# A change to a kernel

A Trainium2 kernel in raw Bass. Each change is traced through the code before it is run; then its result is given, and at the end why.

## The inputs

From the reference program:

~~~python
D_MODEL = 1024
BATCH = 1
SEQ = 512
DEPTH = 1
D_MIX = D_MODEL
D_RG = D_MIX // 2
D_SC = D_MIX - D_RG
RG_HEADS = 8
RG_HEAD_DIM = D_RG // RG_HEADS
RG_CONV = 4
RG_C = 8.0
SC_GROUPS = 8
SC_CONV = 3
D_IN_PROJ = 2 * D_RG + 3 * D_SC
N_GROUPS = 4
EXPERTS_PER_GROUP = 8
N_EXPERTS = N_GROUPS * EXPERTS_PER_GROUP
TOP_K = 2
D_EXPERT = D_MODEL // 4
LN_EPS = 1e-5
DEEPNORM_ALPHA = (2 * DEPTH) ** 0.25
DEEPNORM_BETA = (8 * DEPTH) ** -0.25
kernel_name = "hymba_rglru_shortconv_hmoe_deepnorm"
_drawn_inputs = setup_inputs
def setup_inputs(seed: int = 0) -> dict:
    key = jax.random.key(seed)
    ks = jax.random.split(key, 24)
    f32 = jnp.float32
    nrm = lambda k, shape, scale: jax.random.normal(k, shape, f32) * scale
    x = jax.random.normal(ks[0], (BATCH, SEQ, D_MODEL), f32)
    w_in = nrm(ks[1], (D_MODEL, D_IN_PROJ), D_MODEL ** -0.5)
    rg_conv_w = nrm(ks[2], (RG_CONV, D_RG), RG_CONV ** -0.5)
    rg_conv_b = nrm(ks[3], (D_RG,), 0.02)
    rg_gate_a_w = nrm(ks[4], (RG_HEADS, RG_HEAD_DIM, RG_HEAD_DIM), RG_HEAD_DIM ** -0.5)
    rg_gate_a_b = nrm(ks[5], (D_RG,), 0.02)
    rg_gate_x_w = nrm(ks[6], (RG_HEADS, RG_HEAD_DIM, RG_HEAD_DIM), RG_HEAD_DIM ** -0.5)
    rg_gate_x_b = nrm(ks[7], (D_RG,), 0.02)
    u = jax.random.uniform(ks[8], (D_RG,), f32, 0.9, 0.999)
    sq = u ** (1.0 / RG_C)
    rg_lambda = jnp.log(sq) - jnp.log1p(-sq)
    sc_conv_w = nrm(ks[9], (SC_CONV, D_SC), SC_CONV ** -0.5)
    w_out = nrm(ks[10], (D_MIX, D_MODEL), D_MIX ** -0.5) * DEEPNORM_BETA
    ln1_g = 1.0 + nrm(ks[11], (D_MODEL,), 0.02)
    ln1_b = nrm(ks[12], (D_MODEL,), 0.02)
    router_group_w = nrm(ks[13], (D_MODEL, N_GROUPS), D_MODEL ** -0.5)
    router_group_b = nrm(ks[14], (N_GROUPS,), 0.01)
    router_expert_w = nrm(ks[15], (D_MODEL, N_EXPERTS), D_MODEL ** -0.5)
    router_expert_b = nrm(ks[16], (N_EXPERTS,), 0.01)
    exp_w_gate = nrm(ks[17], (N_EXPERTS, D_MODEL, D_EXPERT), D_MODEL ** -0.5)
    exp_w_up = nrm(ks[18], (N_EXPERTS, D_MODEL, D_EXPERT), D_MODEL ** -0.5)
    exp_w_down = nrm(ks[19], (N_EXPERTS, D_EXPERT, D_MODEL), D_EXPERT ** -0.5) * DEEPNORM_BETA
    ln2_g = 1.0 + nrm(ks[20], (D_MODEL,), 0.02)
    ln2_b = nrm(ks[21], (D_MODEL,), 0.02)
    return {"x": x, "w_in": w_in, "rg_conv_w": rg_conv_w, "rg_conv_b": rg_conv_b,
            "rg_gate_a_w": rg_gate_a_w, "rg_gate_a_b": rg_gate_a_b,
            "rg_gate_x_w": rg_gate_x_w, "rg_gate_x_b": rg_gate_x_b,
            "rg_lambda": rg_lambda, "sc_conv_w": sc_conv_w, "w_out": w_out,
            "ln1_g": ln1_g, "ln1_b": ln1_b,
            "router_group_w": router_group_w, "router_group_b": router_group_b,
            "router_expert_w": router_expert_w, "router_expert_b": router_expert_b,
            "exp_w_gate": exp_w_gate, "exp_w_up": exp_w_up, "exp_w_down": exp_w_down,
            "ln2_g": ln2_g, "ln2_b": ln2_b}
def setup_inputs(seed=0):
    import zlib
    import numpy as np
    out = dict(_drawn_inputs(seed))
    spreads = {}
    factors = {'rg_gate_a_b': 36.758,
     'rg_gate_x_b': 35.302,
     'router_group_b': 18.269,
     'router_expert_b': 8.0,
     'ln2_g': 8.72,
     'ln2_b': 8.116}
    for name, (base, spread) in spreads.items():
        noise = np.random.default_rng([zlib.crc32(name.encode()), seed]).standard_normal(out[name].shape)
        drawn = base * np.exp(spread * noise) if base else spread * noise
        out[name] = __import__('jax').numpy.asarray(drawn.astype(out[name].dtype))
    for name, factor in factors.items():
        out[name] = (out[name] * factor).astype(out[name].dtype)
    return out
~~~

## The kernel

This version passes the check below. Parts that the changes do not touch are left out, as marked.

~~~python
from contextlib import ExitStack
import concourse.bass as bass
from concourse import mybir
F32 = mybir.dt.float32
F32R = mybir.dt.float32r
BF16 = mybir.dt.bfloat16
U32 = mybir.dt.uint32
I32 = mybir.dt.int32
ALU = mybir.AluOpType
ACT = mybir.ActivationFunctionType
AX = mybir.AxisListType.X
# ... lines 12 to 18 stand in the diff
ALPHA = 2.0 ** 0.25
FAR = 1e30
RNE = 12582912.0
# ... lines 22 to 27 left out
):
    _, T, D = x.shape
    RG_TAPS, D_RG = rg_conv_w.shape
    SC_TAPS, D_SC = sc_conv_w.shape
    N_GROUPS = router_group_w.shape[1]
    N_EXP, _, F = exp_w_gate.shape
    PER_GROUP = N_EXP // N_GROUPS
    NR = N_GROUPS + N_EXP
    TT = T // P
    KT = D // P
    CT = D_RG // P
    H = D // 2
    CHUNK = 2048
# ... lines 41 to 44 left out
    HL = 3
    PER_BLOCK = D_RG // WCOLS
    MAX_OVER = TOP_K * T // BLOCK
    ITEMS = N_EXP + MAX_OVER
    assert T == 512 and D == 1024 and D_RG == D_SC == 512 and F == 256 and N_OUT == 4
    PARAMS = RG_TAPS + 4 + SC_TAPS
    P_RGW, P_RGB, P_AB, P_XB, P_LAM, P_SCW = 0, RG_TAPS, RG_TAPS + 1, RG_TAPS + 2, RG_TAPS + 3, RG_TAPS + 4
    with ExitStack() as ctx:
        base = -(-nc.sbuf_base // 64) * 64
        place = [base]
        def at(name, shape, dt, offset):
            return nc.alloc_sbuf_tensor_at(name, shape, dt, offset=offset)
        def sb(name, shape, dt=F32):
            n = 4 if dt != BF16 else 2
            for s in shape[1:]:
                n *= s
# ... lines 61 to 69 stand in the diff
        par = sb("par", [P, CT, PARAMS])
        c8 = sb("c8", [P, CT])
        nc8 = sb("nc8", [P, CT])
        sp = sb("sp", [P, 6, CT])
        wr = sb("wr", [P, KT, NR])
# ... lines 75 to 99 left out
        y_rows = sb("y_rows", [P, ITEMS], U32)
# ... lines 101 to 110 left out
        vexp = sb("vexp", [P, TT])
        wsum = sb("wsum", [P, TT])
        weight = sb("weight", [P, TOP_K, TT])
        iota_f = sb("iota_f", [P, 160])
        down4, down32 = iota_f[:, 0:N_GROUPS], iota_f[:, 4:4 + N_EXP]
        up_slot = iota_f[:, 36:36 + BLOCK]
# ... lines 117 to 129 stand in the diff
        assert place[0] - shared_y >= 8192
        ring = place[0]
# ... lines 132 to 137 stand in the diff
        xT_hi = at("xT_hi", [P, KT, T], F32R, ring)
        xT_lo = at("xT_lo", [P, KT, T], F32R, ring + 16384)
        chan = ring + 32768
        PAD = RG_TAPS - 1
        rg_pad = [at(f"rg_pad{j}", [P, PAD + T], F32, chan + 2080 * j) for j in range(CT)]
        assert 2080 * CT <= 8320
# ... lines 144 to 157 left out
        w_hi = [at(f"w_hi{b}", [P, CHUNK], F32R, ring + (3 + b) * SLOT) for b in range(HL)]
        w_lo = [at(f"w_lo{b}", [P, CHUNK], F32R, ring + (3 + b) * SLOT + 8192) for b in range(HL)]
        y_at = [ring + (3 + s) * SLOT + 16384 + 4096 * h for s in range(3) for h in range(2)] + [shared_y, shared_y + 4096]
        y_hi = [at(f"y_hi{k}", [P, T], F32R, y_at[k]) for k in range(KT)]
        y_lo = [at(f"y_lo{k}", [P, T], F32R, y_at[k] + 2048) for k in range(KT)]
        par_rows = at("par_rows", [PARAMS, D_RG], F32, shared)
        iota_i = at("iota_i", [P, 160], I32, y_at[5])
        tanh3 = at("tanh3", [P, T], F32, y_at[6])
# ... lines 166 to 173 stand in the diff
        over_cmp = at("over_cmp", [1, MAX_OVER, N_EXP], F32, spare + 6144)
        prod = at("prod", [P, TOP_K, TT, N_EXP], F32, spare + 8192)
        chosen = at("chosen", [P, TOP_K, TT, N_EXP], F32, spare + 9216)
        masked = at("masked", [P, TT, N_EXP], F32, spare + 10240)
        masked2 = at("masked2", [P, TT, N_EXP], F32, spare + 10752)
        ekey = at("ekey", [P, TT, N_EXP], F32, spare + 11264)
        table = at("table", [P, ITEMS], F32, spare + 11776)
        table_x = at("table_x", [P, ITEMS], F32, spare + 12032)
        empty = at("empty", [P, ITEMS], F32, spare + 12288)
        h1_rows = nc.dram_tensor("h1_rows", (2 * T, H), F32, kind="Internal").ap()
        y_pairs = nc.dram_tensor("y_pairs", (2 * TOP_K * T, H), F32, kind="Internal").ap()
        psum = [ctx.enter_context(nc.psum_tensor(f"bank{b}", [P, 512], F32)) for b in range(8)]
        def sem(name):
# ... lines 187 to 199 stand in the diff
        const_pool = sem("const_pool")
        const_done = sem("const_done")
        pads_zero = sem("pads_zero")
        par_turned = sem("par_turned")
        par_ready = sem("par_ready")
        x_turned = sem("x_turned")
        xT_hi_ready = sem("xT_hi_ready")
        xT_lo_ready = sem("xT_lo_ready")
        w_hi_ready = sem("w_hi_ready")
        w_lo_ready = sem("w_lo_ready")
# ... lines 210 to 231 left out
        h1_ready = sem("h1_ready")
        h1_stored = sem("h1_stored")
        h1_turned = sem("h1_turned")
# ... lines 235 to 239 left out
        hot_ready = sem("hot_ready")
        table_summed = sem("table_summed")
# ... lines 242 to 253 stand in the diff
        xTg_ready = sem("xTg_ready")
        gu_summed = sem("gu_summed")
# ... lines 256 to 258 left out
        hidT_ready = sem("hidT_ready")
        dn_summed = sem("dn_summed")
# ... lines 261 to 272 stand in the diff
        out_rows = out.rearrange("a t d -> (a t) d")
        row = lambda v: v.rearrange("(a n) -> a n", a=1)
# ... lines 275 to 281 left out
        def static(i):
            return isinstance(i, int)
        def gu_of(w, e):
            w = w[e:e + 1] if static(e) else w[bass.ds(e, 1)]
            return w.rearrange("a (h p j) f -> p (a h) (j f)", h=2, p=P)
        def dn_of(e):
            w = exp_w_down[e:e + 1] if static(e) else exp_w_down[bass.ds(e, 1)]
# ... lines 289 to 320 stand in the diff
                k = KT if c < N_IN else KT // 2
                sp_.dma_start(raw[c % 2][:, :].rearrange("p (k n) -> p k n", k=k),
                              w_in_chunk(c) if c < N_IN else w_out_chunk(c)).then_inc(raw_in[c % 2], 16)
            def load_gu(e, s, done):
                sp_.dma_start(gu_place(s, 0), gu_of(exp_w_gate, e)).then_inc(done, 16)
                sp_.dma_start(gu_place(s, 1), gu_of(exp_w_up, e)).then_inc(done, 16)
            def load_dn(e, s, done):
                sp_.dma_start(wdn[s][:, :, :].rearrange("p j d -> p (j d)"), dn_of(e)).then_inc(done, 16)
            sp_.wait_ge(chunk_used, N_IN)
            sp_.wait_ge(y_lo_ready, KT)
            for s in range(3):
                load_gu(s, s, gu_in[s])
                load_dn(s, s, dn_in[s])
            early = (N_CHUNKS - 3) % HL
            sp_.wait_ge(chunk_used, N_CHUNKS - 2)
            load_gu(3 + early, 3 + early, gu_in[3 + early])
            sp_.wait_ge(mixed, 2 * TT)
            for s in range(3, RING):
# ... lines 339 to 377 stand in the diff
                               base=0, pattern=[[-1, P]], channel_multiplier=1).then_inc(ident_done, 1)
            for w, dst in ((rg_gate_a_w, wga), (rg_gate_x_w, wgx)):
# ... lines 380 to 400 left out
            pool.dma_start(ln_g[:, :], row(ln1_g).to_broadcast([P, D])).then_inc(ln1_in, 16)
            pool.dma_start(ln_b[:, :], row(ln1_b).to_broadcast([P, D])).then_inc(ln1_in, 16)
            pool.dma_start(wr[:, :, 0:N_GROUPS], router_group_w.rearrange("(k p) n -> p k n", p=P)).then_inc(router_in, 16)
            pool.dma_start(wr[:, :, N_GROUPS:NR], router_expert_w.rearrange("(k p) n -> p k n", p=P)).then_inc(router_in, 16)
            pool.dma_start(rbias[:, 0:N_GROUPS], row(router_group_b).to_broadcast([P, N_GROUPS])).then_inc(router_in, 16)
            pool.dma_start(rbias[:, N_GROUPS:NR], row(router_expert_b).to_broadcast([P, N_EXP])).then_inc(router_in, 16)
            pool.wait_ge(y_ready, CT)
            for j in range(CT):
                pool.memset(sc_pad[j][:, 0:SC_TAPS - 1], 0.0).then_inc(pads_zero, 1)
            for t in range(TT):
                pool.wait_ge(h1_ready, t + 1)
                pool.dma_start(h1_rows[2 * t * P:2 * (t + 1) * P, :].rearrange("(p a) h -> p (a h)", a=2), xres[:, t, :]).then_inc(h1_stored, 16)
# ... lines 413 to 418 left out
            pool.wait_ge(xg_zero, RING // 2)
            pool.wait_ge(rows_ready, 1)
            pool.wait_ge(h1_stored, 16 * TT)
# ... lines 422 to 425 left out
            def scatter(b, rows):
                pool.indirect_dma_start(out=y_pairs, out_offset=bass.IndirectOffsetOnAxis(ap=rows, axis=0),
                                        in_=ys[b][:, :], in_offset=None,
                                        bounds_check=2 * TOP_K * T - 1, oob_is_err=False).then_inc(y_scattered[b], 16)
            for i in range(RING):
                if i == RING // 2:
                    for b in range(RING // 2, RING):
# ... lines 433 to 446 stand in the diff
                pool.tensor_tensor(held[:, :], held[:, :], held[:, :], ALU.mult).then_inc(pool_chain, 1)
                pool.tensor_copy(x_row_now[:, :], x_rows[:, bass.ds(i, 1)]).then_inc(pool_chain, 1)
                pool.tensor_copy(y_row_now[:, :], y_rows[:, bass.ds(i, 1)]).then_inc(pool_chain, 1)
# ... lines 450 to 452 left out
                gather(0, x_row_now[:, :])
                pool.wait_ge(pool_chain, n + 5)
# ... lines 455 to 473 stand in the diff
                    act.activation(dst[2 * (c % 2) + n], psum[(2 * c + n) % 4][:, :], func).then_inc(act_evacuated, 1)
# ... lines 475 to 481 stand in the diff
            act.wait_ge(lam_abs, 1)
            act.activation(sp[:, 1, :], sp[:, 0, :], ACT.Exp, scale=-1.0).then_inc(lam_exp, 1)
            pad_dst = [t[:, PAD:PAD + T] for t in rg_pad]
            for s in range(N_CHUNKS - 2):
                split_hi(s + 2)
# ... lines 487 to 490 left out
                if s == 4:
                    for j in range(CT):
                        act.wait_ge(gates_summed, j + 1)
                        act.activation(gr[j][:, :], psum[4 + 2 * (j % 2)][:, :], ACT.Sigmoid, bias=par[:, j, P_AB:P_AB + 1]).then_inc(gates_ready, 1)
                        act.activation(gi[j][:, :], psum[5 + 2 * (j % 2)][:, :], ACT.Sigmoid, bias=par[:, j, P_XB:P_XB + 1]).then_inc(gates_ready, 1)
# ... lines 496 to 499 left out
                if s in (5, 6):
                    act.wait_ge(xc_ready, CT)
                    evacuate(s - 1, ACT.Copy, [t[:, :] for t in sc_c])
                if s == 5:
                    act.wait_ge(c8_ready, 1)
                    for j in range(CT):
                        act.wait_ge(gates_ready, 2 * j + 1)
                        act.activation(th[j], gr[j][:, :], ACT.Tanh, scale=nc8[:, j:j + 1]).then_inc(act_chain, 1)
                        act.wait_ge(act_chain, j + 1)
                        act.activation(gr[j][:, :], gr[j][:, :], ACT.Exp, scale=c8[:, j:j + 1]).then_inc(decay_in, 1)
# ... lines 510 to 515 left out
            def copy_h1T(t):
                for n in range(2):
                    act.wait_ge(h1_turned, 2 * t + n + 1)
                    if t >= 2:
                        act.wait_ge(logits_summed, t - 1)
                    act.activation(h1T[t % 2][:, 4 * n:4 * n + 4, :], psum[4 + 2 * (t % 2) + n][:, :], ACT.Copy).then_inc(h1T_ready, 1)
            for t in range(TT):
# ... lines 523 to 525 left out
                act.activation(xres[:, t, :], xres[:, t, :], ACT.Identity, bias=shift[:, t:t + 1], scale=rstd[:, t:t + 1]).then_inc(normed, 1)
                if t >= 1:
                    copy_h1T(t - 1)
            copy_h1T(TT - 1)
# ... lines 530 to 538 stand in the diff
                act.activation(gated[b][:, :], psum[2 + b][0:BLOCK, 0:F], ACT.Silu).then_inc(gated_ready, 1)
            def copy_y(i, b, yb, scattered):
                act.wait_ge(dn_summed, i + 1)
# ... lines 542 to 559 stand in the diff
                act.activation(pair_y[t][1][:, :], pair_y[t][1][:, :], ACT.Identity, bias=shift[:, t:t + 1], scale=rstd[:, t:t + 1]).then_inc(normed2, 1)
# ... lines 561 to 576 stand in the diff
                pe.matmul(dst, a_hi, b_hi, start=start, stop=False)
                pe.matmul(dst, a_hi, b_lo, start=False, stop=False)
                return pe.matmul(dst, a_lo, b_hi, start=False, stop=stop)
            for c in range(N_IN):
                hi, lo = (w[c % HL][:, :].rearrange("p (k n) -> p k n", k=KT) for w in (w_hi, w_lo))
                pe.wait_ge(w_hi_ready, c + 1)
                pe.wait_ge(w_lo_ready, c + 1)
                for n in range(2):
                    if c < 2:
                        pe.wait_ge(xT_lo_ready, 2 * c + n + 1)
# ... lines 587 to 591 left out
                    for k in range(KT):
                        if c == 0 and n == 0:
                            pe.wait_ge(xT_hi_ready, k + 1)
                            pe.wait_ge(xT_lo_ready, k + 1)
                        mm = products(bank[:, :], hi[:, k, n * P:(n + 1) * P], lo[:, k, n * P:(n + 1) * P],
                                      xT_hi[:, k, :], xT_lo[:, k, :], k == 0, k == KT - 1)
# ... lines 598 to 603 stand in the diff
                        pe.wait_ge(xc_ready, j + 1)
                        if j >= 2:
                            pe.wait_ge(gates_ready, 2 * (j - 2) + 2)
                        for w, bank in ((wga, psum[4 + 2 * (j % 2)]), (wgx, psum[5 + 2 * (j % 2)])):
                            for q in range(2):
                                h = slice(64 * q, 64 * q + 64)
                                mm = pe.matmul(bank[h, :], w[h, j, :], conv[j][h, :], start=True, stop=True)
                        mm.then_inc(gates_summed, 1)
            def out_products(c, t, first, last):
# ... lines 613 to 615 left out
                for k in range(4):
                    y = slice(t * P, (t + 1) * P)
                    mm = products(bank[:, :], y_hi[4 * kh + k][:, y], y_lo[4 * kh + k][:, y], hi[:, k, :], lo[:, k, :],
                                  first and k == 0, last and k == 3)
                return mm
            for c in (N_IN, N_IN + 1):
                pe.wait_ge(w_hi_ready, c + 1)
                pe.wait_ge(w_lo_ready, c + 1)
                kh = (c - N_IN) % 2
                pe.wait_ge(y_hi_ready, CT * (kh + 1))
                pe.wait_ge(y_lo_ready, CT * (kh + 1))
                for t in range(TT):
                    mm = out_products(c, t, kh == 0, kh == 1)
                    if kh == 1:
                        mm.then_inc(mixed, 1)
# ... lines 631 to 637 left out
            def turn_h1(t):
# ... lines 639 to 641 left out
                for n in range(2):
                    for k in range(4):
                        mm = pe.transpose(psum[4 + 2 * (t % 2) + n][:, k * P:(k + 1) * P], xres[:, t, (4 * n + k) * P:(4 * n + k + 1) * P], ident[:, :])
                    mm.then_inc(h1_turned, 1)
            def router(t):
# ... lines 647 to 649 left out
                for k in range(KT):
                    mm = pe.matmul(psum[t][:, 0:NR], h1T[t % 2][:, k, :], wr[:, k, :], start=k == 0, stop=k == KT - 1)
# ... lines 652 to 665 left out
            for t in range(TT + 1):
                dst = psum[0][:, t * N_EXP:(t + 1) * N_EXP]
                for q in range(min(t, TT)):
                    mm = pe.matmul(dst, ones[:, :], chosen_b[:, q, :], start=q == 0, stop=t == TT and q == TT - 1)
                if t < TT:
                    mm = pe.matmul(dst, tri[:, :], chosen_b[:, t, :], start=t == 0, stop=True)
            mm.then_inc(counted, 1)
            pe.wait_ge(hot_ready, 2)
            for n in range(TOP_K * TT):
                mm = pe.matmul(psum[1][:, 0:ITEMS], hot_slot[:, n, :], hot_item[:, n, :], start=n == 0, stop=n == TOP_K * TT - 1)
            mm.then_inc(table_summed, 1)
            def turn_x(i, b, g, lag, gathered):
                pe.wait_ge(x_gathered[g], gathered)
                wait_free(pe, xTg_ready, i, lag)
                for j in range(4):
                    rows = xg[g][:, :].rearrange("p (m j) -> p j m", j=4)[:, j, :]
                    mm = pe.transpose(psum[b][:, j * P:(j + 1) * P], rows, ident[:, :])
                mm.then_inc(xg_turned, 1)
            def gate_up(i, s, b, lag, loads):
                pe.wait_ge(gu_in[s], 32 * loads)
                pe.wait_ge(xTg_ready, i + 1)
                wait_free(pe, hid_ready, i, lag)
                for k in range(KT):
                    h, j = divmod(k, 4)
                    for which in range(2):
                        mm = pe.matmul(psum[2 + b][BLOCK * which:BLOCK * which + BLOCK, 0:F],
                                       xTg[b][:, j, h * BLOCK:(h + 1) * BLOCK], wgu[s][:, which, k, :],
                                       start=k == 0, stop=k == KT - 1)
                mm.then_inc(gu_summed, 1)
            def turn_hid(i, b, lag):
                pe.wait_ge(hid_ready, i + 1)
                wait_free(pe, hidT_ready, i, lag)
                for j in range(2):
                    cols = hid[b][:, :].rearrange("p (m j) -> p j m", j=2)[:, j, :]
                    mm = pe.transpose(psum[4 + b][:, j * P:(j + 1) * P], cols, ident[:, :])
                mm.then_inc(hid_turned, 1)
            def down(i, s, b, lag, loads):
                pe.wait_ge(dn_in[s], 16 * loads)
                pe.wait_ge(hidT_ready, i + 1)
                wait_free(pe, y_copied, i, lag)
                for j in range(2):
                    for n in range(2):
# ... lines 708 to 726 stand in the diff
            overflow(pe, pe_over)
        @block.vector
        def _(dve_):
            v = dve_
            chain = [0]
            def link(ins):
# ... lines 733 to 750 stand in the diff
            link(v.reciprocal(tmp, tmp))
            link(v.tensor_tensor(q, e, tmp, ALU.mult))
            link(v.tensor_tensor(q2, q, q, ALU.mult))
            link(v.tensor_scalar(ser, q2, 1.0 / (2 * LOG_TERMS + 1), None, ALU.mult))
            for n in range(LOG_TERMS - 1, 0, -1):
                link(v.scalar_tensor_tensor(out=ser, in0=ser, scalar=1.0 / (2 * n + 1), in1=q2, op0=ALU.add, op1=ALU.mult))
# ... lines 757 to 761 left out
            def taps(dst, src, j, first, n, bias, done=None):
# ... lines 763 to 767 left out
                for i in range(n - 1):
                    ins = v.scalar_tensor_tensor(out=dst, in0=src(i), scalar=w(i), in1=dst, op0=ALU.mult, op1=ALU.add)
                    if i == n - 2 and done is not None:
                        ins.then_inc(done, 1)
# ... lines 772 to 825 left out
            def residual(n):
                h, t = divmod(n, TT)
                part = xres[:, t, h * H:(h + 1) * H]
# ... lines 829 to 904 left out
            v.tensor_tensor(hot_slot[:, :, :].rearrange("p n (h s) -> p n h s", h=2),
                            up_slot.unsqueeze(1).unsqueeze(1).to_broadcast([P, NP, 2, BLOCK]),
                            slot[:, :].unsqueeze(2).unsqueeze(3).to_broadcast([P, NP, 2, BLOCK]), ALU.is_equal).then_inc(hot_ready, 1)
            link(v.tensor_tensor(hot_item[:, :, :], up_item.unsqueeze(1).to_broadcast([P, NP, ITEMS]),
                                 item[:, :].unsqueeze(2).to_broadcast([P, NP, ITEMS]), ALU.is_equal))
            v.tensor_tensor(hot_item[:, :, :], hot_item[:, :, :], pair1.unsqueeze(2).to_broadcast([P, NP, ITEMS]), ALU.mult).then_inc(hot_ready, 1)
# ... lines 911 to 920 left out
            link(v.tensor_tensor(x_rows[:, :], table_x[:, :], table[:, :], ALU.add))
            v.tensor_copy(y_rows[:, :], table[:, :]).then_inc(rows_ready, 1)
            v.wait_ge(gexp_ready, 2)
            link(v.tensor_reduce(gsum[:, :], gexp[:, :, :], AX, ALU.add))
# ... lines 925 to 931 stand in the diff
                v.tensor_copy(xTg[b][:, :, :], psum[b][:, :].rearrange("p (j m) -> p j m", j=4)).then_inc(xTg_ready, 1)
            def make_hid(i, b, lag):
                v.wait_ge(gated_ready, i + 1)
                wait_free(v, hid_turned, i, lag)
                v.tensor_tensor(hid[b][0:BLOCK, :], gated[b][:, :], psum[2 + b][BLOCK:2 * BLOCK, 0:F], ALU.mult).then_inc(hid_ready, 1)
            def copy_hidT(i, b, lag):
# ... lines 938 to 948 stand in the diff
            def dve_over(j):
                i = j + N_EXP
                copy_xT(i, 0, 1)
# ... lines 952 to 977 stand in the diff
def kernel(**inputs):
    import numpy as _np
# ... lines 980 to 984 left out
    for name in _INS:
        a = _np.ascontiguousarray(inputs[name])
        arrays[f"in_{name}"] = a
        args.append(nc.dram_tensor(f"in_{name}", a.shape, _mybir.dt.from_np(a.dtype), kind="ExternalInput").ap())
    shape = tuple(inputs["x"].shape)
    args.append(nc.dram_tensor("out_0", shape, _mybir.dt.float32, kind="ExternalOutput").ap())
# ... lines 991 to 993 left out
~~~

## The check

Each version is built for the chip and then run in the instruction-level simulator with its race detector on. The run must end, and the outputs must be finite and agree with the reference within bounds. A version can fail by a data race, a semaphore race, a deadlock, NaN or inf, wrong values, a read of memory that it has not written, or a refusal by the build. The simulator fills memory that was never written with NaN and refuses most reads of bytes that still belong to an earlier tile.

## Change 1, to the kernel above

~~~diff
--- before.py
+++ after.py
@@ -12,7 +12,7 @@
 P = 128
 BLOCK = 64
 RING = 6
-YBUFS = 3
+FIRST = RING + 1
 TOP_K = 2
 RG_C = 8.0
 LN_EPS = 1e-5
@@ -61,9 +61,6 @@
             t = at(name, shape, dt, place[0])
             place[0] += -(-n // 32) * 32
             return t
-        xres = sb("xres", [P, TT, D])
-        ln_g = sb("ln_g", [P, D])
-        ln_b = sb("ln_b", [P, D])
         ident = sb("ident", [P, P])
         tri = sb("tri", [P, P], BF16)
         ones = sb("ones", [P, P], BF16)
@@ -117,13 +114,18 @@
         pair1 = iota_f[:, 100:100 + TOP_K * TT]
         half = iota_f[:, 108:109]
         up_item = iota_f[:, 112:160]
+        first_place = place[0]
+        xres = sb("xres", [P, TT, D])
+        ln_g = sb("ln_g", [P, D])
+        ln_b = sb("ln_b", [P, D])
+        wgu_first = at("wgu_first", [P, 2, KT, F], F32, first_place)
+        wdn_first = at("wdn_first", [P, 2, D], F32, first_place + 16384)
         shared = place[0]
         xTg = [sb(f"xTg{b}", [P, 4, P]) for b in range(2)]
         gated = [sb(f"gated{b}", [BLOCK, F]) for b in range(2)]
         hid = [sb(f"hid{b}", [P, F]) for b in range(2)]
         hidT = [sb(f"hidT{b}", [P, 2, BLOCK]) for b in range(2)]
-        ys = [sb(f"ys{b}", [P, H]) for b in range(YBUFS)]
-        place[0] = max(place[0], shared + 16384)
+        ys = [sb(f"ys{b}", [P, H]) for b in range(4)]
         gelu_g = at("gelu_g", [P, CT, T], F32, shared)
         h1T = [at(f"h1T{b}", [P, KT, P], F32, shared + 4096 * b) for b in range(2)]
         shared_y = shared + 8192
@@ -132,6 +134,8 @@
         SLOT = 24576
         wgu = [at(f"wgu{s}", [P, 2, KT, F], F32, ring + s * SLOT) for s in range(RING)]
         wdn = [at(f"wdn{s}", [P, 2, D], F32, ring + s * SLOT + 16384) for s in range(RING)]
+        wgu.append(wgu_first)
+        wdn.append(wdn_first)
         spare = ring + RING * SLOT
         assert spare + 16384 <= nc.sbuf_usable_end, (spare, nc.sbuf_usable_end)
         raw = [at(f"raw{b}", [P, CHUNK], F32, spare + 8192 * b) for b in range(2)]
@@ -166,8 +170,12 @@
         wga = at("wga", [P, CT, 64], F32, y_at[7])
         wgx = at("wgx", [P, CT, 64], F32, y_at[7] + 2048)
         th = [tanhs[:, j, :] for j in range(3)] + [tanh3[:, :]]
+        h1 = at("h1", [P, TT, D], F32, ring + SLOT)
+        ln2g = at("ln2g", [P, D], F32, ring + SLOT + 16384)
+        ln2b = at("ln2b", [P, D], F32, ring + SLOT + 20480)
         pair_y = [[at(f"pair_y{k}_{t}", [P, D], F32, ring + 2 * SLOT + 4096 * (TOP_K * t + k)) for k in range(TOP_K)] for t in range(TT)]
         xg = [at(f"xg{b}", [P, H], F32, spare + 2048 * b) for b in range(RING)]
+        ys += [at(f"ys{b}", [P, H], F32, spare + 2048 * (RING + b - 4)) for b in range(4, RING)]
         assert 4096 + 4 * TOP_K * TT * ITEMS <= RING // 2 * 2048
         hot_slot = at("hot_slot", [P, TOP_K * TT, P], F32, spare)
         hot_item = at("hot_item", [P, TOP_K * TT, ITEMS], F32, spare + 4096)
@@ -187,13 +195,13 @@
             return ctx.enter_context(nc.semaphore(name))
         params_in = sem("params_in")
         gates_in = sem("gates_in")
-        x_in = [sem(f"x_in{t}") for t in range(TT)]
+        x_in = [sem(f"x_in{h}") for h in range(2)]
         raw_in = [sem(f"raw_in{b}") for b in range(2)]
         ln1_in = sem("ln1_in")
         ln2_in = sem("ln2_in")
         router_in = sem("router_in")
-        gu_in = [sem(f"gu_in{s}") for s in range(RING)]
-        dn_in = [sem(f"dn_in{s}") for s in range(RING)]
+        gu_in = [sem(f"gu_in{s}") for s in range(RING + 1)]
+        dn_in = [sem(f"dn_in{s}") for s in range(RING + 1)]
         over_gu_in = sem("over_gu_in")
         over_dn_in = sem("over_dn_in")
         ident_done = sem("ident_done")
@@ -242,12 +250,13 @@
         rows_ready = sem("rows_ready")
         gdiff_ready = sem("gdiff_ready")
         gexp_ready = sem("gexp_ready")
+        weights_ready = sem("weights_ready")
         dve = sem("dve_chain")
         act_chain = sem("act_chain")
         xg_zero = sem("xg_zero")
         hid_zero = sem("hid_zero")
         x_gathered = [sem(f"x_gathered{b}") for b in range(RING)]
-        y_scattered = [sem(f"y_scattered{b}") for b in range(YBUFS)]
+        y_scattered = [sem(f"y_scattered{b}") for b in range(RING)]
         over_x = sem("over_x")
         over_y = sem("over_y")
         xg_turned = sem("xg_turned")
@@ -261,12 +270,14 @@
         y_copied = sem("y_copied")
         pool_chain = sem("pool_chain")
         pairs_in = [sem(f"pairs_in{t}") for t in range(TT)]
-        h1_scaled = sem("h1_scaled")
+        h1_in = sem("h1_in")
+        first_scaled = sem("first_scaled")
         var2_ready = sem("var2_ready")
         dev2_ready = sem("dev2_ready")
         moments2_ready = sem("moments2_ready")
         normed2 = sem("normed2")
         out_ready = sem("out_ready")
+        out_ready_pool = sem("out_ready_pool")
         out_scaled = sem("out_scaled")
         out_stored = sem("out_stored")
         x_rows_dram = x.rearrange("a t d -> (a t) d")
@@ -289,32 +300,40 @@
             return w.rearrange("a (p j) d -> p (a j d)", p=P)
         def gu_place(s, which):
             return wgu[s][:, which, :, :].rearrange("p (h j) f -> p h (j f)", h=2)
+        def slot_of(q):
+            return q if q < FIRST else (q - 1) % RING
+        def loads_of(q, r):
+            return r + (1 if q < FIRST else (q - 1) // RING + 1)
         def rounds(engine, body):
-            for u in range(RING):
-                body(u, u, 0)
-            with engine.Fori(1, N_EXP // RING) as r:
+            head, turns = FIRST + 1, (N_EXP - 1 - (FIRST + 1)) // RING
+            for q in range(head):
+                body(q, 0)
+            with engine.Fori(0, turns) as r:
                 for u in range(RING):
-                    body(r * RING + u, u, r)
-            for u in range(N_EXP % RING):
-                body(N_EXP // RING * RING + u, u, N_EXP // RING)
+                    body(head + u, r)
+            for q in range(head + turns * RING, N_EXP):
+                body(q, 0)
         def overflow(engine, body):
             n = engine.value_load(n_over[0:1, 0:1], min_val=0, max_val=MAX_OVER)
             with engine.If(n > 0):
                 with engine.Fori(0, n) as j:
                     body(j)
-        def before(i, u, r, n):
-            return 16 * (i // n) if static(i) else r * (16 * (RING // n)) + 16 * (u // n)
-        def mains(b, n):
-            return 16 * len(range(b, N_EXP, n))
+        def before(q, r):
+            return r * 16 + 16 * (q // RING) if not static(r) else 16 * (r + q // RING)
+        def mains(b):
+            return 16 * len(range(b, N_EXP, RING))
         def wait_free(eng, done, i, lag):
             if not static(i) or i >= lag:
                 eng.wait_ge(done, i + 1 - lag)
         block = ctx.enter_context(nc.Block())
         @block.sync
         def _(sp_):
-            for t in range(TT):
-                sp_.dma_start(xres[:, t, :], x_rows_dram[t * P:(t + 1) * P, :]).then_inc(x_in[t], 16)
+            def load_x(h):
+                sp_.dma_start(xres[:, :, h * H:(h + 1) * H], x_rows_dram[:, h * H:(h + 1) * H].rearrange("(t p) d -> p t d", p=P)).then_inc(x_in[h], 16)
             for c in range(N_CHUNKS):
+                if c == 1:
+                    load_x(0)
+                    load_x(1)
                 if c >= 2:
                     sp_.wait_ge(w_hi_ready, c - 1)
                     sp_.wait_ge(w_lo_ready, c - 1)
@@ -339,39 +358,54 @@
                 if s != 3 + early:
                     load_gu(s, s, gu_in[s])
                 load_dn(s, s, dn_in[s])
-            def refill(i, u):
-                sp_.wait_ge(gu_summed, i - RING + 1)
-                load_gu(i, u, gu_in[u])
-                sp_.wait_ge(dn_summed, i - RING + 1)
-                load_dn(i, u, dn_in[u])
-            with sp_.Fori(1, N_EXP // RING) as r:
+            sp_.wait_ge(h1_ready, TT)
+            sp_.wait_ge(h1_turned, 2 * TT)
+            sp_.wait_ge(h1_stored, 16 * TT)
+            load_gu(RING, RING, gu_in[RING])
+            load_dn(RING, RING, dn_in[RING])
+            def refill(q, r):
+                i = q + r * RING
+                done = i - RING + (0 if static(r) and q < FIRST + RING else 1)
+                s = slot_of(q)
+                sp_.wait_ge(gu_summed, done)
+                load_gu(i, s, gu_in[s])
+                sp_.wait_ge(dn_summed, done)
+                load_dn(i, s, dn_in[s])
+            for q in range(FIRST, FIRST + RING):
+                refill(q, 0)
+            with sp_.Fori(0, (N_EXP - FIRST - RING) // RING) as r:
                 for u in range(RING):
-                    refill(r * RING + u, u)
-            for u in range(N_EXP % RING):
-                refill(N_EXP // RING * RING + u, u)
+                    refill(FIRST + RING + u, r)
+            for q in range(N_EXP - (N_EXP - FIRST) % RING, N_EXP):
+                refill(q, 0)
+            last_of_1 = max(q for q in range(N_EXP) if slot_of(q) == 1)
+            sp_.wait_ge(dn_summed, last_of_1 + 1)
+            sp_.dma_start(h1[:, :, :].rearrange("p t (a h) -> p t a h", a=2),
+                          h1_rows.rearrange("(t p a) h -> p t a h", p=P, a=2)).then_inc(h1_in, 16)
+            sp_.dma_start(ln2g[:, :], row(ln2_g).to_broadcast([P, D])).then_inc(ln2_in, 16)
+            sp_.dma_start(ln2b[:, :], row(ln2_b).to_broadcast([P, D])).then_inc(ln2_in, 16)
             def load_over(j):
                 e = sp_.value_load(over_exp_i[0:1, bass.ds(j, 1)], min_val=0, max_val=N_EXP - 1)
                 sp_.wait_ge(dn_summed, j + N_EXP)
                 load_gu(e, 0, gu_in[0])
                 load_dn(e, 0, dn_in[0])
             overflow(sp_, load_over)
-            for b in range(1, YBUFS):
-                sp_.wait_ge(y_scattered[b], mains(b, YBUFS))
+            for b in range(1, RING):
+                sp_.wait_ge(y_scattered[b], mains(b))
             n = sp_.value_load(n_over[0:1, 0:1], min_val=0, max_val=MAX_OVER)
-            sp_.wait_ge(y_scattered[0], 16 * n + mains(0, YBUFS))
+            sp_.wait_ge(y_scattered[0], 16 * n + mains(0))
             for t in range(TT):
                 for k in range(TOP_K):
                     src = y_pairs[2 * (k * T + t * P):2 * (k * T + (t + 1) * P), :]
                     sp_.dma_start(pair_y[t][k][:, :], src.rearrange("(p a) h -> p (a h)", a=2)).then_inc(pairs_in[t], 16)
             for t in range(TT):
-                sp_.wait_ge(out_ready, t + 1)
+                if t == TT - 1:
+                    sp_.wait_ge(out_ready, 1)
+                sp_.wait_ge(out_ready_pool, t + 1)
                 sp_.dma_start(out_rows[t * P:(t + 1) * P, :], pair_y[t][1][:, :]).then_inc(out_stored, 16)
             sp_.wait_ge(out_stored, 16 * TT)
         @block.gpsimd
         def _(pool):
-            for n, v in enumerate((rg_conv_w, row(rg_conv_b), row(rg_gate_a_b), row(rg_gate_x_b), row(rg_lambda), sc_conv_w)):
-                at_row = (P_RGW, P_RGB, P_AB, P_XB, P_LAM, P_SCW)[n]
-                pool.dma_start(par_rows[at_row:at_row + v.shape[0], :], v).then_inc(params_in, 16)
             pool.memset(ident[:, :], 0.0).then_inc(ident_done, 1)
             pool.wait_ge(ident_done, 1)
             pool.affine_select(out=ident[:, :], in_=ident[:, :], compare_op=ALU.not_equal, fill=1.0,
@@ -433,14 +467,12 @@
                         pool.memset(xg[b][:, :], 0.0).then_inc(xg_zero, 1)
                     pool.wait_ge(xg_zero, RING)
                 gather(i, x_rows[:, i:i + 1])
-            pool.dma_start(ln_g[:, :], row(ln2_g).to_broadcast([P, D])).then_inc(ln2_in, 16)
-            pool.dma_start(ln_b[:, :], row(ln2_b).to_broadcast([P, D])).then_inc(ln2_in, 16)
             for i in range(N_EXP):
                 if i + RING < N_EXP:
                     pool.wait_ge(xg_turned, i + 1)
                     gather(i % RING, x_rows[:, i + RING:i + RING + 1])
                 pool.wait_ge(y_copied, i + 1)
-                scatter(i % YBUFS, y_rows[:, i:i + 1])
+                scatter(i % RING, y_rows[:, i:i + 1])
             def over_rows(j):
                 i, n = j + N_EXP, j * 5
                 pool.wait_ge(pool_chain, n + 1)
@@ -455,19 +487,31 @@
                 pool.wait_ge(y_copied, i + 1)
                 pool.tensor_tensor(held[:, :], held[:, :], held[:, :], ALU.mult).then_inc(pool_chain, 1)
                 scatter(0, y_row_now[:, :])
-                pool.wait_ge(y_scattered[0], 16 * j + 16 + mains(0, YBUFS))
+                pool.wait_ge(y_scattered[0], 16 * j + 16 + mains(0))
                 pool.wait_ge(pool_chain, n + 6)
             overflow(pool, over_rows)
+            pool.wait_ge(ln2_in, 32)
+            for t in range(TT):
+                z = pair_y[t][1][:, H if t == TT - 1 else 0:D]
+                part = slice(H if t == TT - 1 else 0, D)
+                pool.wait_ge(normed2, t + 1)
+                pool.tensor_tensor(z, z, ln2g[:, part], ALU.mult).then_inc(out_scaled, 1)
+                pool.wait_ge(out_scaled, t + 1)
+                pool.tensor_tensor(z, z, ln2b[:, part], ALU.add).then_inc(out_ready_pool, 1)
         @block.scalar
         def _(act):
-            for k in range(KT):
-                act.wait_ge(x_turned, k + 1)
-                act.activation(xT_hi[:, k, :], psum[k][:, :], ACT.Copy).then_inc(xT_hi_ready, 1)
+            for n, v in enumerate((rg_conv_w, row(rg_conv_b), row(rg_gate_a_b), row(rg_gate_x_b), row(rg_lambda), sc_conv_w)):
+                at_row = (P_RGW, P_RGB, P_AB, P_XB, P_LAM, P_SCW)[n]
+                act.dma_start(par_rows[at_row:at_row + v.shape[0], :], v).then_inc(params_in, 16)
             def split_hi(c):
                 act.wait_ge(raw_in[c % 2], 16 * (c // 2 + 1))
                 if c >= HL:
                     act.wait_ge(chunk_used, c - HL + 1)
                 act.activation(w_hi[c % HL][:, :], raw[c % 2][:, :], ACT.Copy).then_inc(w_hi_ready, 1)
+            split_hi(0)
+            for k in range(KT):
+                act.wait_ge(x_turned, k + 1)
+                act.activation(xT_hi[:, k, :], psum[k][:, :], ACT.Copy).then_inc(xT_hi_ready, 1)
             def evacuate(c, func, dst):
                 for n in range(2):
                     act.wait_ge(projected, 2 * c + n + 1)
@@ -475,7 +519,6 @@
             def y_split_hi(k, src):
                 act.wait_ge(y_ready, k + 1)
                 act.activation(y_hi[k][:, :], src, ACT.Copy).then_inc(y_hi_ready, 1)
-            split_hi(0)
             split_hi(1)
             act.wait_ge(par_ready, 1)
             act.activation(sp[:, 0, :], par[:, :, P_LAM], ACT.Abs).then_inc(lam_abs, 1)
@@ -530,9 +573,6 @@
             act.wait_ge(gdiff_ready, 2)
             act.activation(gexp[:, :, :], gexp[:, :, :], ACT.Exp).then_inc(gexp_ready, 1)
             act.activation(vexp[:, :], vdiff[:, :], ACT.Exp).then_inc(gexp_ready, 1)
-            act.wait_ge(h1_stored, 16 * TT)
-            for t in range(TT):
-                act.activation(xres[:, t, :], xres[:, t, :], ACT.Copy, scale=ALPHA).then_inc(h1_scaled, 1)
             def gate(i, b, lag):
                 act.wait_ge(gu_summed, i + 1)
                 wait_free(act, hid_ready, i, lag)
@@ -542,18 +582,26 @@
                 if not static(scattered) or scattered > 0:
                     act.wait_ge(y_scattered[yb], scattered)
                 act.activation(ys[yb][:, :], psum[6 + b][:, :], ACT.Copy).then_inc(y_copied, 1)
-            def act_item(i, u, r):
-                gate(i, u % 2, 2)
-                if not static(i) or i >= 1:
-                    copy_y(i - 1, (u + 1) % 2, (u - 1) % YBUFS, before(i - 1, u - 1, r, YBUFS))
+            def copy_main_y(q, r):
+                copy_y(q + r * RING, q % 2, q % RING, before(q, r))
+            def act_item(q, r):
+                gate(q + r * RING, q % 2, 2)
+                if q >= 1:
+                    copy_main_y(q - 1, r)
             rounds(act, act_item)
-            last = N_EXP - 1
-            copy_y(last, last % 2, last % YBUFS, before(last, 0, 0, YBUFS))
+            copy_main_y(N_EXP - 1, 0)
             def act_over(j):
                 gate(j + N_EXP, 0, 1)
-                copy_y(j + N_EXP, 0, 0, 16 * j + mains(0, YBUFS))
+                copy_y(j + N_EXP, 0, 0, 16 * j + mains(0))
             overflow(act, act_over)
+            def scale_first(t):
+                act.wait_ge(pairs_in[t], 32)
+                act.wait_ge(weights_ready, 1)
+                act.activation(pair_y[t][0][:, :], pair_y[t][0][:, :], ACT.Copy, scale=weight[:, 0, t:t + 1]).then_inc(first_scaled, 1)
+            scale_first(0)
             for t in range(TT):
+                if t + 1 < TT:
+                    scale_first(t + 1)
                 act.wait_ge(var2_ready, t + 1)
                 act.activation(rstd[:, t:t + 1], rstd[:, t:t + 1], ACT.Sqrt).then_inc(dev2_ready, 1)
                 act.wait_ge(moments2_ready, t + 1)
@@ -561,16 +609,9 @@
         @block.tensor
         def _(pe):
             pe.wait_ge(ident_done, 2)
-            pe.wait_ge(params_in, 16 * 6)
-            for j in range(CT):
-                mm = pe.transpose(psum[7][:, j * PARAMS:(j + 1) * PARAMS], par_rows[:, j * P:(j + 1) * P], ident[0:PARAMS, 0:PARAMS])
-            mm.then_inc(par_turned, 1)
             for k in range(KT):
-                if k == 7:
-                    pe.wait_ge(par_ready, 1)
+                pe.wait_ge(x_in[k // 4], 16)
                 for t in range(TT):
-                    if k == 0:
-                        pe.wait_ge(x_in[t], 16)
                     mm = pe.transpose(psum[k][:, t * P:(t + 1) * P], xres[:, t, k * P:(k + 1) * P], ident[:, :])
                 mm.then_inc(x_turned, 1)
             def products(dst, a_hi, a_lo, b_hi, b_lo, start, stop):
@@ -598,6 +639,11 @@
                     mm.then_inc(projected, 1)
                 pe.wait_ge(projected, 2 * c + 2)
                 pe.nop().then_inc(chunk_used, 1)
+                if c == 0:
+                    pe.wait_ge(params_in, 16 * 6)
+                    for j in range(CT):
+                        mm = pe.transpose(psum[7][:, j * PARAMS:(j + 1) * PARAMS], par_rows[:, j * P:(j + 1) * P], ident[0:PARAMS, 0:PARAMS])
+                    mm.then_inc(par_turned, 1)
                 if c == 3:
                     pe.wait_ge(gates_in, 32)
                     for j in range(CT):
@@ -708,19 +754,23 @@
                         mm = pe.matmul(psum[6 + b][BLOCK * n:BLOCK * n + BLOCK, :], hidT[b][:, j, :],
                                        wdn[s][:, j, n * H:(n + 1) * H], start=j == 0, stop=j == 1)
                 mm.then_inc(dn_summed, 1)
-            def pe_item(i, u, r):
-                if not static(i) or i + 1 < N_EXP:
-                    turn_x(i + 1, (u + 1) % 2, (u + 1) % RING, 2, before(i + 1, u + 1, r, RING) + 16)
-                gate_up(i, u, u % 2, 2, r + 1)
-                if not static(i) or i >= 1:
-                    down(i - 1, (u - 1) % RING, (u + 1) % 2, 2, r + 1 if u else r)
-                turn_hid(i, u % 2, 2)
-            turn_x(0, 0, 0, 2, 16)
+            def turn_main_x(q, r):
+                turn_x(q + r * RING, q % 2, q % RING, 2, before(q, r) + 16)
+            def main_down(q, r):
+                down(q + r * RING, slot_of(q), q % 2, 2, loads_of(q, r))
+            def pe_item(q, r):
+                if not static(r) or q + 1 < N_EXP:
+                    turn_main_x(q + 1, r)
+                gate_up(q + r * RING, slot_of(q), q % 2, 2, loads_of(q, r))
+                if q >= 1:
+                    main_down(q - 1, r)
+                turn_hid(q + r * RING, q % 2, 2)
+            turn_main_x(0, 0)
             rounds(pe, pe_item)
-            down(N_EXP - 1, (N_EXP - 1) % RING, (N_EXP - 1) % 2, 2, N_EXP // RING + 1)
+            main_down(N_EXP - 1, 0)
             def pe_over(j):
-                i, loads = j + N_EXP, j + (N_EXP // RING + 2)
-                turn_x(i, 0, 0, 1, 16 * j + 16 + mains(0, RING))
+                i, loads = j + N_EXP, j + 1 + sum(slot_of(q) == 0 for q in range(N_EXP))
+                turn_x(i, 0, 0, 1, 16 * j + 16 + mains(0))
                 gate_up(i, 0, 0, 1, loads)
                 turn_hid(i, 0, 1)
                 down(i, 0, 0, 1, loads)
@@ -733,18 +783,18 @@
                 chain[0] += 1
                 ins.then_inc(dve, 1)
                 v.wait_ge(dve, chain[0])
+            def split_lo(c):
+                v.wait_ge(w_hi_ready, c + 1)
+                v.tensor_tensor(w_lo[c % HL][:, :], raw[c % 2][:, :], w_hi[c % HL][:, :], ALU.subtract).then_inc(w_lo_ready, 1)
+            split_lo(0)
+            for k in range(KT):
+                v.wait_ge(xT_hi_ready, k + 1)
+                v.tensor_tensor(xT_lo[:, k, :], psum[k][:, :], xT_hi[:, k, :], ALU.subtract).then_inc(xT_lo_ready, 1)
+            split_lo(1)
             v.wait_ge(par_turned, 1)
             v.tensor_copy(par[:, :, :], psum[7][:, 0:CT * PARAMS].rearrange("p (j n) -> p j n", j=CT)).then_inc(par_ready, 1)
             v.wait_ge(par_ready, 1)
             lam = par[:, :, P_LAM]
-            for k in range(KT):
-                v.wait_ge(xT_hi_ready, k + 1)
-                v.tensor_tensor(xT_lo[:, k, :], psum[k][:, :], xT_hi[:, k, :], ALU.subtract).then_inc(xT_lo_ready, 1)
-            def split_lo(c):
-                v.wait_ge(w_hi_ready, c + 1)
-                v.tensor_tensor(w_lo[c % HL][:, :], raw[c % 2][:, :], w_hi[c % HL][:, :], ALU.subtract).then_inc(w_lo_ready, 1)
-            split_lo(0)
-            split_lo(1)
             v.wait_ge(lam_exp, 1)
             e, q, q2, ser, tmp = sp[:, 1, :], sp[:, 2, :], sp[:, 3, :], sp[:, 4, :], sp[:, 5, :]
             link(v.tensor_scalar(tmp, e, 2.0, None, ALU.add))
@@ -925,7 +975,7 @@
             link(v.tensor_scalar(wsum[:, :], vexp[:, :], 1.0, None, ALU.add))
             link(v.tensor_tensor(wsum[:, :], wsum[:, :], gsum[:, :], ALU.mult))
             link(v.reciprocal(weight[:, 0, :], wsum[:, :]))
-            link(v.tensor_tensor(weight[:, 1, :], weight[:, 0, :], vexp[:, :], ALU.mult))
+            v.tensor_tensor(weight[:, 1, :], weight[:, 0, :], vexp[:, :], ALU.mult).then_inc(weights_ready, 1)
             def copy_xT(i, b, lag):
                 v.wait_ge(xg_turned, i + 1)
                 wait_free(v, gu_summed, i, lag)
@@ -938,11 +988,12 @@
                 v.wait_ge(hid_turned, i + 1)
                 wait_free(v, dn_summed, i, lag)
                 v.tensor_copy(hidT[b][:, :, :], psum[4 + b][:, 0:2 * P].rearrange("p (j m) -> p j m", j=2)[:, :, 0:BLOCK]).then_inc(hidT_ready, 1)
-            def dve_item(i, u, r):
-                if not static(i) or i + 1 < N_EXP:
-                    copy_xT(i + 1, (u + 1) % 2, 2)
-                make_hid(i, u % 2, 2)
-                copy_hidT(i, u % 2, 2)
+            def dve_item(q, r):
+                i = q + r * RING
+                if not static(r) or q + 1 < N_EXP:
+                    copy_xT(i + 1, (q + 1) % 2, 2)
+                make_hid(i, q % 2, 2)
+                copy_hidT(i, q % 2, 2)
             v.wait_ge(hid_zero, 2)
             copy_xT(0, 0, 2)
             rounds(v, dve_item)
@@ -952,26 +1003,24 @@
                 make_hid(i, 0, 1)
                 copy_hidT(i, 0, 1)
             overflow(v, dve_over)
-            v.wait_ge(ln2_in, 32)
-            v.wait_ge(h1_scaled, TT)
+            v.wait_ge(h1_in, 16)
+            v.wait_ge(weights_ready, 1)
             def combine(t):
-                z0, z = pair_y[t][0], pair_y[t][1]
+                y0, z = pair_y[t][0][:, :], pair_y[t][1]
                 v.wait_ge(pairs_in[t], 32)
-                link(v.scalar_tensor_tensor(out=z0[:, :], in0=z0[:, :], scalar=weight[:, 0, t:t + 1], in1=xres[:, t, :], op0=ALU.mult, op1=ALU.add))
-                link(v.scalar_tensor_tensor(out=z[:, :], in0=z[:, :], scalar=weight[:, 1, t:t + 1], in1=z0[:, :], op0=ALU.mult, op1=ALU.add))
+                v.wait_ge(first_scaled, t + 1)
+                link(v.scalar_tensor_tensor(out=y0, in0=h1[:, t, :], scalar=ALPHA, in1=y0, op0=ALU.mult, op1=ALU.add))
+                link(v.scalar_tensor_tensor(out=z[:, :], in0=z[:, :], scalar=weight[:, 1, t:t + 1], in1=y0, op0=ALU.mult, op1=ALU.add))
                 for h in range(2):
                     link(v.bn_stats(stats[:, t, h, :], z[:, h * H:(h + 1) * H]))
                 finish_moments(t, var2_ready, dev2_ready, moments2_ready)
-            def scale_out(t):
-                z = pair_y[t][1]
-                v.wait_ge(normed2, t + 1)
-                link(v.tensor_tensor(z[:, :], z[:, :], ln_g[:, :], ALU.mult))
-                v.tensor_tensor(z[:, :], z[:, :], ln_b[:, :], ALU.add).then_inc(out_ready, 1)
             for t in range(TT):
                 combine(t)
-                if t >= 1:
-                    scale_out(t - 1)
-            scale_out(TT - 1)
+            z = pair_y[TT - 1][1][:, 0:H]
+            v.wait_ge(normed2, TT)
+            v.wait_ge(ln2_in, 32)
+            link(v.tensor_tensor(z, z, ln2g[:, 0:H], ALU.mult))
+            v.tensor_tensor(z, z, ln2b[:, 0:H], ALU.add).then_inc(out_ready, 1)
 _INS = ["x", "w_in", "rg_conv_w", "rg_conv_b", "rg_gate_a_w", "rg_gate_a_b", "rg_gate_x_w", "rg_gate_x_b",
         "rg_lambda", "sc_conv_w", "w_out", "ln1_g", "ln1_b", "router_group_w", "router_group_b",
         "router_expert_w", "router_expert_b", "exp_w_gate", "exp_w_up", "exp_w_down", "ln2_g", "ln2_b"]
~~~

### Trace

1. Hunks in order.
 - `FIRST = 7` replaces `YBUFS`.
 - `xres`, `ln_g`, `ln_b` move to `first_place`, and `wgu_first`/`wdn_first` lie over them. `ys` gets four buffers in the shared area. The pad to 16384 goes.
 - Slot 6 joins `wgu`/`wdn`. `h1`, `ln2g`, `ln2b` are laid in slot 1. `ys[4..5]` are laid at spare+12288.
 - Semaphores: `x_in` by halves, 7 `gu_in`/`dn_in`, `weights_ready`, 6 `y_scattered`, `h1_in`, `first_scaled`, `out_ready_pool`.
 - `slot_of`, `loads_of`, `rounds`, `before`, `mains` are rewritten.
 - Sync: x by halves after chunk 0, slot 6 load, new `refill`, h1 and ln2 loads, output waits.
 - Pool loses the parameter and ln2 DMAs, scatters by `i % RING`, and scales the output at the end.
 - ACT issues the parameter DMAs, does `split_hi(0)` first, and scales first pairs instead of `xres`.
 - PE turns x first and parameters after c == 0 into `psum[7]`. Items use `slot_of`.
 - DVE splits first, copies par later, and has a new `combine` and half of the last output.

2. Space. `xres` is 16384 bytes and the gains 4096 each, so `wgu_first` (16384) and `wdn_first` (2·1024·4 = 8192) cover exactly those 24576. The shared area is xTg 4096 + gated 2048 + hid 2048 + hidT 1024 + ys 8192 = 17408, against 16384 before: growth 1024. `place[0] - shared_y` is 9216, so that assert holds. Ring, spare, shared area and first slot come to 147456 + 16384 + 17408 + 24576 = 205824. The remaining small tensors include left-out lines 75 to 110, so the total cannot be formed. A refusal for space stays possible but small.

3. Do `ys[4]` (spare+12288 to 14336) and `ys[5]` (to 16384) hit live bytes? `xg` ends at spare+12288. `empty` shares the start of `ys[4]`, and `raw[1]` covers both. `raw` ends with the splits, before `mixed` reaches 8. ACT writes `ys[4]` only after `dn_summed` 5, which follows gathers that wait on `rows_ready`, which DVE sends after the table work. The readers of `empty` are in left-out lines 911 to 920, ahead of the linked `x_rows` operation. `ys[3]` ends at shared+17408 and overlaps the tail of `y_lo[7]`. That is read by out-products before any item on the in-order PE.

4. Slots and loads. q = 0..6 gives slots 0..6, 7→0, 12→5, 13→0. Sync: q = 7 waits `done` = 1 (expert 0 left slot 0), and q = 12 waits 6 (expert 5). The loop runs 19 // 6 = 3 trips with i = 13..30. For i = 13, done = 8 and the former user is expert 7, right. i = 30: slot 5, former user 24, done 25. The tail is range(31, 32): done 26, former user 25 in slot 0. No load is missing.

5. `rounds`: head 8, turns 23 // 6 = 3, so loop items are 8..25 and the tail 26..31. In the loop q = 13, r = 2 is i = 25: slot 0, loads 2+3 = 5, and slot 0 saw 0, 7, 13, 19, 25, the fifth. `main_down(7, r)` at r = 1 is i = 13: slot 0, loads 3, the third. Banks use q % 2, and adding 6r keeps parity. `turn_main_x(14, 2)` is i = 26, gathered 32+32+16 = 80; buffer 2 saw 2, 8, 14, 20, 26, so five gathers, 80. `pe_over` loads are j + 1 + 6, since slot 0 holds 0, 7, 13, 19, 25, 31. Correct.

6. The y counts: `copy_main_y(7, r)` waits 16r+16 on `y_scattered[1]`; at r = 0 only item 1 was scattered there, 16. `mains(0)` is 96 and `mains(2)` is 80. The overflow waits 16j + 96. Each buffer's next scatter waits on `y_copied`, which waits on the earlier scatter, so no two DMAs on one semaphore are in flight.

7. Is slot 6 loaded over live `xres` or gains? Sync waits `h1_ready` TT, `h1_turned` 8 and `h1_stored` 64. These cover the DVE gain and bias as far as shown, the PE transposes and the stores. The ACT scaling of `xres`, its only later reader, is removed with `h1_scaled`, and so is its wait in `combine`. None of these waits depends on an expert item, so sync cannot hang there before the refills.

8. x by halves: `load_x(0)` brings columns 0..511, and PE waits `x_in[k // 4]`, so k = 3 reads columns 384..511 of half 0 and k = 4 waits half 1. DVE's residual comes after `mixed`, behind those waits.

9. The parameters now reach `psum[7]` after c == 0. Does that overwrite x's turn for k = 7? PE in c == 0, n == 0 waits `xT_hi_ready` 8 and `xT_lo_ready` 8, so both readers are done. The next write of bank 7 is the gates with j = 1, after `xc_ready` 2, whose taps DVE computes after `par_ready`. Banks for c = 1 and 2 are 2, 3, 0, 1. `par_rows` lies under `gelu_g`, but ACT waits `par_ready` before any evacuation, and all eleven rows are written by the six DMAs waited at 96.

10. Is there a cycle in the prologue? ACT: DMAs, `split_hi(0)`, eight copies, `split_hi(1)`, then `par_ready`. DVE: `split_lo(0)`, eight `xT_lo`, `split_lo(1)`, then `par_turned`. PE finishes c = 0 with first splits only, then waits `params_in`, whose DMAs are ACT's first instructions. Sync at c = 2 needs `w_hi_ready` 1 and `w_lo_ready` 1. Every wait is met by an earlier instruction.

11. `h1` in slot 1: experts 1, 8, 14, 20, 26, so `last_of_1` = 26 and the wait is `dn_summed` 27. `down(26)` waits `hidT_ready` 27, which follows `gate_up(26)`, so both halves of the slot are free. The source row 2(128t+p)+a equals the store's order, and `h1_stored` 64 was waited for. Dim 0 of the SBUF side is the partition. `h1` ends where ln2g starts, and `pair_y` starts at ring+49152, the end of slot 1. Overflow reloads slot 0 only.

12. The tail. `scale_first` waits `pairs_in[t]` 32 and `weights_ready`, whose producer follows a linked write of `weight[:, 0]`. The activation's scale is a [P,1] operand, which the Trainium skill's ScalarE page allows beside an immediate. `combine` gives ALPHA·h1 + w0·y0, then + w1·y1, the same sum as before. ACT issues `scale_first(t+1)` before waiting `var2_ready` t+1, and DVE's `combine(t)` needs only `first_scaled` t+1, so there is no cycle.

13. Pool takes whole rows for t = 0..2 and columns 512..1023 for t = 3; DVE takes 0..511. Both wait `normed2` and `ln2_in` 32, and Pool waits `out_scaled` between its multiply and add. All operands are in SBUF, so the Trainium skill's ban on GpSimd in PSUM is not touched. Sync waits `out_ready_pool` t+1 and, at t = 3, `out_ready` 1. Any other use of `out_scaled` would be in unseen lines.

14. Weighing: no fault is reached in the printed lines. The riskiest new access is slot 6's load over `xres` and the layer-norm gains, closed by `sp_.wait_ge(h1_turned, 2 * TT)` with the `h1_ready` and `h1_stored` waits beside it. What remains is space, up 1 KiB against an unseen total, and unseen readers. The forecast is a pass.

Verdict before the run: it passes the check (chance of passing: 83 in 100).

### Result

The version passed the check.

## Why change 1 passed

A near version deadlocked:

~~~text
DeadlockException: Deadlock detected!
simulate(): machine quiescent with 5 timeline(s) still parked — deadlock:
  The program has branches, so an instruction said to be still to come may never run.
  Core 0: PE is stuck at I-2468 (EventSemaphore, just before kernel.py:753): dn_in6 (Sem122) is 16 and must be >= 32. Everything found on this core that adds to it has run; SP I-293 (DMACopy, kernel.py:346) is the last in program order.
[cut]
~~~

From that version to this one:

~~~diff
--- before.py
+++ after.py
@@ -306,10 +306,11 @@
             return r + (1 if q < FIRST else (q - 1) // RING + 1)
         def rounds(engine, body):
-            for q in range(FIRST):
+            head, turns = FIRST + 1, (N_EXP - 1 - (FIRST + 1)) // RING
+            for q in range(head):
                 body(q, 0)
-            with engine.Fori(0, (N_EXP - FIRST) // RING) as r:
+            with engine.Fori(0, turns) as r:
                 for u in range(RING):
-                    body(FIRST + u, r)
-            for q in range(N_EXP - (N_EXP - FIRST) % RING, N_EXP):
+                    body(head + u, r)
+            for q in range(head + turns * RING, N_EXP):
                 body(q, 0)
         def overflow(engine, body):
~~~

The change could most easily have broken in the looped `main_down(q - 1, r)`: there the first body's predecessor is `head - 1`, its slot is one fixed number for every trip, and its load count is `r` plus a constant. Slot 6 belongs to expert 6 alone, since `return q if q < FIRST else (q - 1) % RING` gives it to no other, and it is loaded once.

`head, turns = FIRST + 1, (N_EXP - 1 - (FIRST + 1)) // RING` makes `head` 8. The looped predecessor is then 7, slot 0, with loads r + 2. At r = 1 the item is 13, the third expert in slot 0 after 0 and 7, and the count is 3. Expert 6 is handled statically, in the body of q = 7.

The near version loops from `FIRST`, so its first body calls `main_down(6, r)`. At r = 1 that is item 12, which sits in slot 5, yet PE waits on slot 6 for two loads. The message shows exactly that: `dn_in6` is 16 and must be >= 32, with nothing left to add to it.

The `N_EXP - 1` in `turns` also matters: 24 // 6 would be four trips, reaching item 31 with `not static(r)` true, so `turn_main_x` would wait for an item 32 (not run). The slot rule comes from the code, and the message confirms it; the trip count rests on the code alone.

On a chip. No chip run of this version is shown, and a pass in the simulator leaves that open.

The trace in hindsight. Step 5 decided it: it ran `main_down(7, r)` at r = 1 as item 13, slot 0, loads 3, and its numbers recount correctly. It did not say that a head of 7 would have failed.

Step 7 is false where it calls the ACT scaling of `xres` "its only later reader": the old `combine` also read it, as `in1=xres[:, t, :]`. That read is gone too, replaced by `h1[:, t, :]`, so the conclusion stands. Step 12 is too narrow where it says that `combine(t)` "needs only `first_scaled` t+1": it also waits `pairs_in[t]`, and it hands `finish_moments` the semaphore `dev2_ready`, which ACT raises after `var2_ready` t+1. ACT has issued `scale_first(t + 1)` by then, so its finding of no cycle stands.

Steps 2, 3, 7, 8, 9 and 13 rested partly on left-out lines: the space total, the readers of `empty`, the gain and bias, the order of the residual, the taps, and other uses of `out_scaled`. The pass settles the space and shows that the simulator found no race in the others.

To carry over. When a loop body also handles the previous item with a slot and load count taken from its unrolled index, check that index's predecessor on the second trip: a one-time slot must not fall on it.
